# A change to a kernel

A Trainium2 kernel in raw Bass. Each change is traced through the code before it is run; then its result is given, and at the end why.

## The inputs

From the reference program:

~~~python
D_MODEL = 1024
BATCH = 1
SEQ = 2048
DEPTH = 1
HEAD_DIM = 64
RET_WIDTH = D_MODEL // 4
RET_HEADS = RET_WIDTH // HEAD_DIM
RET_CHUNK = 128
CONV_WIDTH = D_MODEL // 4
CONV_K = 3
NSA_WIDTH = D_MODEL // 2
NSA_HEADS = NSA_WIDTH // HEAD_DIM
NSA_KV_GROUPS = 2
NSA_HPG = NSA_HEADS // NSA_KV_GROUPS
NSA_KV_WIDTH = NSA_KV_GROUPS * HEAD_DIM
CMP_LEN = 32
CMP_STRIDE = 16
SLC_LEN = 64
SLC_TOPK = 8
SLC_QBLOCK = 32
WIN_LEN = 256
WIN_QBLOCK = 128
MIX_WIDTH = RET_WIDTH + CONV_WIDTH + NSA_WIDTH
D_FF = 4 * D_MODEL
XPOS_BASE = 10000.0
EPS = 1e-6
NEG_INF = -1e30
FORCE_BONUS = 1e4
IN_WIDTHS = (RET_WIDTH,) * 4 + (CONV_WIDTH,) * 3 + (NSA_WIDTH,) + (NSA_KV_WIDTH,) * 6 + (3 * NSA_HEADS,)
IN_WIDTH = sum(IN_WIDTHS)
kernel_name = 'hybrid_retnet_shortconv_nsa_block'
_drawn_inputs = setup_inputs
def setup_inputs(seed: int = 0) -> dict:
    key = jax.random.key(seed)
    ks = jax.random.split(key, 18)
    f32 = jnp.float32
    def nrm(k, shape, scale):
        return jax.random.normal(k, shape, f32) * scale
    return {
        'x': nrm(ks[0], (BATCH, SEQ, D_MODEL), 1.0),
        'norm_mix': 1.0 + nrm(ks[1], (DEPTH, D_MODEL), 0.05),
        'w_in': nrm(ks[2], (DEPTH, D_MODEL, IN_WIDTH), D_MODEL ** -0.5),
        'conv_w': nrm(ks[3], (DEPTH, CONV_K, CONV_WIDTH), CONV_K ** -0.5),
        'nsa_q_norm': 1.0 + nrm(ks[4], (DEPTH, HEAD_DIM), 0.05),
        'nsa_k_norm': 1.0 + nrm(ks[5], (DEPTH, HEAD_DIM), 0.05),
        'cmp_pe_k': nrm(ks[6], (DEPTH, CMP_LEN, HEAD_DIM), 0.1),
        'cmp_w1_k': nrm(ks[7], (DEPTH, CMP_LEN * HEAD_DIM, HEAD_DIM), (CMP_LEN * HEAD_DIM) ** -0.5),
        'cmp_w2_k': nrm(ks[8], (DEPTH, HEAD_DIM, HEAD_DIM), HEAD_DIM ** -0.5),
        'cmp_pe_v': nrm(ks[9], (DEPTH, CMP_LEN, HEAD_DIM), 0.1),
        'cmp_w1_v': nrm(ks[10], (DEPTH, CMP_LEN * HEAD_DIM, HEAD_DIM), (CMP_LEN * HEAD_DIM) ** -0.5),
        'cmp_w2_v': nrm(ks[11], (DEPTH, HEAD_DIM, HEAD_DIM), HEAD_DIM ** -0.5),
        'w_out': nrm(ks[12], (DEPTH, MIX_WIDTH, D_MODEL), MIX_WIDTH ** -0.5),
        'norm_mlp': 1.0 + nrm(ks[13], (DEPTH, D_MODEL), 0.05),
        'w_up': nrm(ks[14], (DEPTH, D_MODEL, D_FF), D_MODEL ** -0.5),
        'w_down': nrm(ks[15], (DEPTH, D_FF, D_MODEL), D_FF ** -0.5),
    }
def setup_inputs(seed=0):
    import zlib
    import numpy as np
    out = dict(_drawn_inputs(seed))
    spreads = {}
    factors = {'nsa_q_norm': 8.0, 'nsa_k_norm': 8.0, 'cmp_pe_k': 8.0, 'cmp_pe_v': 3.375}
    for name, (base, spread) in spreads.items():
        noise = np.random.default_rng([zlib.crc32(name.encode()), seed]).standard_normal(out[name].shape)
        drawn = base * np.exp(spread * noise) if base else spread * noise
        out[name] = jnp.asarray(drawn.astype(out[name].dtype))
    for name, factor in factors.items():
        out[name] = (out[name] * factor).astype(out[name].dtype)
    return out
~~~

## The kernel

This version passes the check below. Parts that the changes do not touch are left out, as marked.

~~~python
from contextlib import ExitStack
import numpy as np
import concourse.bass as bass
from concourse import mybir
ALU = mybir.AluOpType
ACT = mybir.ActivationFunctionType
F32 = mybir.dt.float32
F32R = mybir.dt.float32r
BF16 = mybir.dt.bfloat16
AX_X = mybir.AxisListType.X
P = 128
BANK = 512
EPS = 1e-6
class Space:
    def __init__(self, nc, stack, phase):
        self.nc, self.stack, self.phase = nc, stack, phase
    def sb(self, name, shape, dt=F32):
        return self.stack.enter_context(self.nc.sbuf_tensor(f"{self.phase}_{name}", shape, dt))
    def ps(self, name, shape, dt=F32):
        return self.stack.enter_context(self.nc.psum_tensor(f"{self.phase}_{name}", shape, dt))
    def sem(self, name):
        return self.stack.enter_context(self.nc.semaphore(f"{self.phase}_{name}"))
    def sems(self, name, n):
        return [self.sem(f"{name}{i}") for i in range(n)]
def projection_phase(nc, x, norm_mix, w_in, identity, z):
    S, D = x.shape
    N = w_in.shape[1]
    KT = D // P
    HALVES = 2
    TT = S // P // HALVES
    NB = 9
    BW = N // NB
    RING = 3
    GB = D // BANK
    ZR = 4
    XR = 4
# ... lines 37 to 40 left out
        ident = m.sb("ident", [P, P])
        gain = m.sb("gain", [P, D])
        neg_half = m.sb("neg_half", [P, 1])
        xt = m.sb("x_tile", [P, XR, D])
        xn = m.sb("x_normed", [P, 2, D])
        squares = m.sb("squares", [P, 2, D], BF16)
        sum_sq = m.sb("sum_sq", [P, 2])
        mean_sq = m.sb("mean_sq", [P, 2])
        rstd = m.sb("rstd", [P, 2])
        h_hi = m.sb("hT_hi", [P, KT, TT * P], F32R)
        h_lo = m.sb("hT_lo", [P, KT, TT * P], F32R)
        w_raw = m.sb("w_raw", [P, RING, KT, BW])
        w_hi = m.sb("w_hi", [P, RING, KT, BW], F32R)
        w_lo = m.sb("w_lo", [P, RING, KT, BW], F32R)
        z_out = m.sb("z_out", [P, ZR, BW])
        tp = [m.ps(f"transposed{i}", [P, BANK]) for i in range(2 * GB)]
        acc = [m.ps(f"acc{i}", [P, BANK]) for i in range(ZR)]
        const_in = m.sem("const_in")
        const_set = m.sem("const_set")
        x_in = m.sems("x_in", XR)
        squared = m.sem("squared")
        mean_done = m.sem("mean_done")
        rstd_done = m.sem("rstd_done")
        normed = m.sem("normed")
        transposed = m.sem("transposed")
        hi_done = m.sem("hi_done")
        lo_done = m.sem("lo_done")
        w_loaded = m.sems("w_loaded", RING)
        w_hi_done = m.sem("w_hi_done")
        w_lo_done = m.sem("w_lo_done")
        product = m.sem("product")
# ... lines 72 to 74 left out
        block = stack.enter_context(nc.Block())
# ... lines 76 to 80 left out
            def load_w(n, u, col):
                if not isinstance(n, int) or n >= RING:
                    sp.wait_ge(w_lo_done, n - RING + 1)
                sp.dma_start(w_raw[:, u, :, :], w_view[:, :, bass.ds(col, BW)]).then_inc(w_loaded[u], 16)
# ... lines 85 to 114 left out
            def load_x(n):
                if n < HALVES * TT:
                    if n >= XR:
                        act.wait_ge(normed, n - XR + 1)
                    act.dma_start(xt[:, n % XR, :], x[n * P:(n + 1) * P, :]).then_inc(x_in[n % XR], 16)
            def square(n):
                act.wait_ge(x_in[n % XR], 16 * (n // XR + 1))
                if n >= 2:
                    act.wait_ge(mean_done, n - 1)
                nc.scalar.activation(squares[:, n % 2, :], xt[:, n % XR, :], ACT.Square,
                                     accum_out=sum_sq[:, n % 2:n % 2 + 1]).then_inc(squared, 1)
            def high(n):
                act.wait_ge(transposed, n + 1)
                c = n % TT * P
                for g in range(GB):
                    copy = nc.scalar.copy(h_hi[:, 4 * g:4 * g + 4, c:c + P],
                                          tp[n % 2 * GB + g][:, :].rearrange("p (k c) -> p k c", c=P))
                copy.then_inc(hi_done, 1)
# ... lines 133 to 194 left out
            def norm(n):
                b = n % 2
                dve.wait_ge(rstd_done, n + 1)
                if n >= 2:
                    dve.wait_ge(transposed, n - 1)
                nc.vector.scalar_tensor_tensor(
                    out=xn[:, b, :], in0=xt[:, n % XR, :], scalar=rstd[:, b:b + 1], in1=gain[:, :],
                    op0=ALU.mult, op1=ALU.mult).then_inc(normed, 1)
            def low(n):
                dve.wait_ge(hi_done, n + 1)
                c = n % TT * P
                for g in range(GB):
                    sub = nc.vector.tensor_tensor(
                        h_lo[:, 4 * g:4 * g + 4, c:c + P],
                        tp[n % 2 * GB + g][:, :].rearrange("p (k c) -> p k c", c=P),
                        h_hi[:, 4 * g:4 * g + 4, c:c + P].bitcast(F32), ALU.subtract)
                sub.then_inc(lo_done, 1)
# ... lines 212 to 241 left out
            def multiply(n, u, t):
                if t == 0:
                    pe.wait_ge(w_lo_done, n + 1)
                s = t % ZR
                pe.wait_ge(copied, n * TT + (t + 1))
                rows = slice(t * P, (t + 1) * P)
                for k in range(KT):
                    for a, w in ((h_hi, w_hi), (h_lo, w_hi), (h_hi, w_lo)):
                        mm = nc.tensor.matmul(acc[s][:, 0:BW], a[:, k, rows], w[:, u, k, :],
                                              start=k == 0 and a is h_hi and w is w_hi,
                                              stop=k == KT - 1 and w is w_lo)
                mm.then_inc(product, 1)
            def transpose(n):
                pe.wait_ge(normed, n + 1)
                if n >= 2:
                    pe.wait_ge(lo_done, n - 1)
                for k in range(KT):
                    mm = nc.tensor.transpose(tp[n % 2 * GB + k // 4][:, k % 4 * P:k % 4 * P + P],
                                             xn[:, n % 2, k * P:(k + 1) * P], ident[:, :])
                mm.then_inc(transposed, 1)
# ... lines 262 to 293 left out
GROUPS = 2
HPG = 4
NSA_HEADS = GROUPS * HPG
STRIDE, CMP_LEN, SLC_LEN, TOPK = 16, 32, 64, 8
# ... lines 298 to 303 left out
WR = WIN_TILES + 1
QR = 3
# ... lines 306 to 310 left out
        self.ident = m.sb("ident", [P, P])
# ... lines 312 to 330 left out
    S = z.shape[0]
    NT = S // P
# ... lines 333 to 337 left out
        ident = consts.ident
# ... lines 339 to 346 left out
        gain = consts.k_gains
# ... lines 348 to 354 left out
        rstd = m.sb("rstd", [P, GROUPS])
# ... lines 356 to 359 left out
        ident_in = m.sem("ident_in")
# ... lines 361 to 372 left out
        first = m.sem("first_product")
# ... lines 374 to 377 left out
        squares = m.sem("squares")
# ... lines 379 to 384 left out
        block = stack.enter_context(nc.Block())
# ... lines 386 to 555 left out
class Plan:
    def __init__(self, tiles):
        units = tiles * GROUPS
        first = self.front(0) + self.select(0) + self.front(1) + self.selected_maxima(0)
        self.steps = self.prep(0) + merge(first, self.prep(1))
        for u in range(units):
# ... lines 562 to 566 left out
            if u + 2 < units:
                pieces = self.prep(i + 2) if i + 2 < tiles else []
                half = len(pieces) // GROUPS
# ... lines 570 to 622 left out
def mixers_phase(nc, z, tables, consts, cmp_k, cmp_v, mixed_out):
    S = z.shape[0]
    NT = S // P
# ... lines 626 to 628 left out
    RW = RET_HEADS * HEAD
    CW = CC - CB_
    PR = 5
    SR = 4
    LOADS = 5
    with ExitStack() as stack:
        m = Space(nc, stack, "mix")
        ident, ident_bf, ones = consts.ident, consts.ident_bf, consts.ones
# ... lines 637 to 646 left out
        mixed = m.sb("mixed", [P, QR, 2 * RW + NSA_HEADS * HEAD])
# ... lines 648 to 665 left out
        rstd = m.sb("rstd", [P, NSA_HEADS + 2 * GROUPS])
# ... lines 667 to 699 left out
        squared = m.sem("squared")
# ... lines 701 to 704 left out
        normed = m.sem("normed")
# ... lines 706 to 733 left out
        block = stack.enter_context(nc.Block())
# ... lines 735 to 745 left out
        def _(sp):
# ... lines 747 to 776 left out
        def _(pool):
# ... lines 778 to 838 left out
        def _(act):
            for step in plan.steps:
                kind, u = step[0], step[1]
# ... lines 842 to 918 left out
                elif kind == "scores":
# ... lines 920 to 923 left out
                    if step[2] == CMP:
                        ins = nc.scalar.copy(probs[:, p % PR, :], score_ps[n % 2][:, :])
                    else:
                        ins = nc.scalar.activation(probs[:, p % PR, :], score_ps[n % 2][:, :], ACT.Exp)
                    ins.then_inc(score_read, 1)
        @block.vector
        def _(dve):
# ... lines 931 to 941 left out
            for step in plan.steps:
                kind, u = step[0], step[1]
                if kind == "prep":
# ... lines 945 to 977 left out
                    elif piece == "low":
# ... lines 979 to 982 left out
                        nc.vector.tensor_tensor(q_pack[:, :, HEAD:].bitcast(F32R), qn[:, :, :], q_pack[:, :, 0:HEAD],
                                                ALU.subtract).then_inc(packs_ready, 1)
                    elif piece == "read scores":
                        dve.wait_ge(prep_sum, fill_n(i, "scores") + 1)
                        nc.vector.tensor_tensor(ret_scores[:, :, :].rearrange("p h c -> p (h c)"),
                                                prep_ps[:, :], decay[:, :, :].rearrange("p h c -> p (h c)"),
                                                ALU.mult).then_inc(prep_read_dve, 1)
                    elif piece == "read output":
# ... lines 991 to 998 left out
                        nc.vector.tensor_tensor(state[:, :, :], state[:, :, :], bank[:, 1, :, :],
                                                ALU.add).then_inc(prep_read_dve, 1)
                    elif piece == "output sums":
                        dve.wait_ge(o_squared, i + 1)
                        nc.vector.tensor_reduce(o_ssq[:, :], o_sq[:, :, :], AX_X, ALU.add).then_inc(o_ssq_ready, 1)
                elif kind == "compressed":
# ... lines 1005 to 1009 left out
                    nc.vector.tensor_scalar(neg_max[:, CMP, :], top[:, CMP, :], MASKED / 10, -1.0,
                                            ALU.max, ALU.mult).then_inc(cmp_max_ready, 1)
# ... lines 1012 to 1031 left out
                elif kind == "post":
# ... lines 1033 to 1044 left out
                    if branch == CMP:
# ... lines 1046 to 1066 left out
                        nc.vector.tensor_scalar(selection[:, 64:64 + NBLK], chosen[:, :], -1e38, MASKED,
                                                ALU.is_gt, ALU.mult).then_inc(sel_ready, 1)
                        dve.wait_ge(sel_ready, u + 1)
                    else:
# ... lines 1071 to 1074 left out
                        nc.vector.tensor_tensor(weighted[:, :, :], out[:, :, 0:HEAD], bc(weight[:, :], HEAD),
                                                ALU.mult).then_inc(read, 1)
                        dve.wait_ge(read, count)
                        add = nc.vector.tensor_tensor(dst, dst, weighted[:, :, :], ALU.add)
                        if branch == SLC:
                            add.then_inc(nsa_mixed, 1)
# ... lines 1081 to 1084 left out
        def _(pe):
            pe.wait_ge(cleared, 1)
            for step in plan.steps:
                kind, u = step[0], step[1]
# ... lines 1089 to 1164 left out
                elif kind == "select":
                    pe.wait_ge(sel_ready, u + 1)
                    pe.wait_ge(front_read, 2 * u + 2)
                    nc.tensor.transpose(front_ps[:, BANK - P:], selection[:, :], ident[:, :]).then_inc(select_sum, 1)
# ... lines 1169 to 1176 left out
                elif kind == "scores":
# ... lines 1178 to 1182 left out
                    if branch == CMP:
# ... lines 1184 to 1187 left out
                        continue
                    pe.wait_ge(score_read, plan.scores_n[u, branch, "row"] + 1)
                    heads = slice(g * HPG, (g + 1) * HPG)
                    if branch == WIN:
                        ka, kb, cols, qa = ka_w, kb_w, slice(j % WR * P, (j % WR + 1) * P), qa_w
                        mask = {i: causal[:, :], i - 2: beyond[:, :]}.get(j)
                    else:
                        ka, kb, cols, qa = ka_s, kb_s, slice(j * P, (j + 1) * P), qa_s
                        mask = causal[:, :] if j == i else None
                    nc.tensor.matmul(bank[:, :], ka[0:MAX_ROW + 1, g, cols], qa[0:MAX_ROW + 1, qr, heads, :],
                                     start=True, stop=False)
                    mm = nc.tensor.matmul(bank[:, :], kb[:, g, cols], qb[:, qr, heads, :], start=False,
                                          stop=mask is None)
                    if mask is not None:
# ... lines 1202 to 1204 left out
                elif kind == "values":
# ... lines 1206 to 1229 left out
                elif kind == "turn":
                    branch = step[2]
                    pe.wait_ge(lift_done[branch], u + 1)
                    bank = selected_ps[u % 2] if branch == SLC else front_ps
                    for h in range(HPG):
                        mm = nc.tensor.transpose(bank[:, h * VROWS:(h + 1) * VROWS],
# ... lines 1236 to 1408 stand in the diff
    TT = T // P
    GROUPS = S // T
    FB = 2 * P
    FT = FB // P
    NB = FF // FB
    CB = D // BANK
# ... lines 1415 to 1422 stand in the diff
        y = m.sb("y", [P, 2, TT, D])
        xn = m.sb("x_normed", [P, TT, D])
        squares = m.sb("squares", [P, TT, D], BF16)
        sum_sq = m.sb("sum_sq", [P, TT])
        mean_sq = m.sb("mean_sq", [P, TT])
        rstd = m.sb("rstd", [P, TT])
        h_hi = m.sb("hT_hi", [P, KT, T], F32R)
        h_lo = m.sb("hT_lo", [P, KT, T], F32R)
        up_raw = m.sb("up_raw", [P, KT, FB])
        up_hi = m.sb("up_hi", [P, 2, KT, FB], F32R)
        up_lo = m.sb("up_lo", [P, 2, KT, FB], F32R)
        dn_raw = m.sb("down_raw", [P, FT, D])
        dn_hi = m.sb("down_hi", [P, 2, FT, D], F32R)
        dn_lo = m.sb("down_lo", [P, 2, FT, D], F32R)
        relu = m.sb("relu", [P, 2, T])
        f = m.sb("f", [P, 2, T])
        f_hi = m.sb("f_hi", [P, 2, FT, T], F32R)
        f_lo = m.sb("f_lo", [P, 2, FT, T], F32R)
        tp = [m.ps(f"transposed{i}", [P, BANK]) for i in range(GB)]
        up_ps = [m.ps(f"up{i}", [P, BANK]) for i in range(2)]
        acc = [m.ps(f"acc{i}", [P, BANK]) for i in range(AR)]
# ... lines 1444 to 1449 stand in the diff
        rstd_done = m.sem("rstd_done")
        normed = m.sem("normed")
        transposed = m.sem("transposed")
        hi_done = m.sem("hi_done")
        lo_done = m.sem("lo_done")
        up_loaded = m.sem("up_loaded")
        dn_loaded = m.sem("down_loaded")
        up_hi_done = m.sem("up_hi_done")
        dn_hi_done = m.sem("down_hi_done")
        up_lo_done = m.sem("up_lo_done")
        dn_lo_done = m.sem("down_lo_done")
        up_sum = m.sem("up_sum")
        relu_done = m.sem("relu_done")
        f_done = m.sem("f_done")
        f_hi_done = m.sem("f_hi_done")
        f_lo_done = m.sem("f_lo_done")
        dn_sum = m.sem("down_sum")
# ... lines 1467 to 1504 stand in the diff
        @block.gpsimd
        def _(pool):
            pool.sem_inc(up_lo_done, 1)
            pool.sem_inc(dn_lo_done, 1)
            nc.gpsimd.memset(neg_half[:, :], -0.5).then_inc(const_set, 1)
            pool.wait_ge(const_set, 1)
            def split_up(n, b):
                pool.wait_ge(up_hi_done, n + 1)
                nc.gpsimd.tensor_tensor(up_lo[:, b, :, :], up_raw[:, :, :], up_hi[:, b, :, :].bitcast(F32),
                                        ALU.subtract).then_inc(up_lo_done, 1)
            def split_down(n, b):
                pool.wait_ge(dn_hi_done, n + 1)
                nc.gpsimd.tensor_tensor(dn_lo[:, b, :, :], dn_raw[:, :, :], dn_hi[:, b, :, :].bitcast(F32),
                                        ALU.subtract).then_inc(dn_lo_done, 1)
            def root(g):
                if g >= 1:
                    pool.wait_ge(normed, g * TT)
                for t in range(TT):
                    pool.wait_ge(squared, g * TT + t + 1)
                    nc.gpsimd.tensor_scalar(mean_sq[:, t:t + 1], sum_sq[:, t:t + 1], 1.0 / D, EPS,
                                            ALU.mult, ALU.add).then_inc(mean_done, 1)
# ... lines 1526 to 1544 stand in the diff
                act.wait_ge(up_loaded, n * 16 + 16)
                act.wait_ge(up_sum, (n + 1) * FT)
                nc.scalar.copy(up_hi[:, b, :, :], up_raw[:, :, :]).then_inc(up_hi_done, 1)
            def split_down(n, b):
# ... lines 1549 to 1555 stand in the diff
                    act.wait_ge(f_done, k + 1)
                    nc.scalar.activation(relu[:, t % 2, :], up_ps[t % 2][:, :], ACT.Relu).then_inc(relu_done, 1)
                for t in range(FT):
# ... lines 1559 to 1607 stand in the diff
                for t in range(FT):
                    k = n * FT + t
                    dve.wait_ge(relu_done, k + 3)
                    dve.wait_ge(f_lo_done, k + 1)
                    nc.vector.tensor_tensor(f[:, t % 2, :], relu[:, t % 2, :], relu[:, t % 2, :],
                                            ALU.mult).then_inc(f_done, 1)
                for t in range(FT):
                    dve.wait_ge(f_hi_done, n * FT + (t + 1))
                    nc.vector.tensor_tensor(f_lo[:, b, t, :], f[:, t % 2, :], f_hi[:, b, t, :].bitcast(F32),
                                            ALU.subtract).then_inc(f_lo_done, 1)
            def add(n, yb, sums=range(SUMS)):
                for i in sums:
                    tt, c = divmod(i, CB)
                    cols = slice(c * BANK, (c + 1) * BANK)
                    dve.wait_ge(dn_sum, n * SUMS + (2 * SUMS + i + 1))
# ... lines 1623 to 1668 stand in the diff
                pe.wait_ge(up_lo_done, n + 2)
                for t in range(FT):
                    pe.wait_ge(relu_done, n * FT + (t + 1))
                    cols = slice(t * P, (t + 1) * P)
                    for k in range(KT):
                        for w, h in ((up_hi, h_hi), (up_lo, h_hi), (up_hi, h_lo)):
                            mm = nc.tensor.matmul(up_ps[t % 2][:, :], w[:, b, k, cols], h[:, k, :],
# ... lines 1676 to 1720 stand in the diff
    angle = (np.arange(S, dtype=f)[:, None] * inv_freq[None, :]).astype(f)
    cos, sin = np.cos(angle), np.sin(angle)
    rotation = np.stack([np.repeat(cos, 2, axis=1), np.stack([-sin, sin], axis=-1).reshape(S, HEAD)], axis=1)
    log_gamma = np.log(f(1) - f(2) ** (f(-5) - np.arange(RET_HEADS, dtype=f))).astype(f)
    idx = np.arange(P, dtype=f)
    rel = idx[None, :] - idx[:, None]
    scale = f(HEAD ** -0.5)
    decay = np.where(rel[:, None, :] >= 0, np.exp(log_gamma[None, :, None] * np.maximum(rel, 0)[:, None, :]), 0) * scale
    row_decay = np.stack([np.exp(log_gamma[None, :] * (idx[:, None] + 1)),
                          np.exp(log_gamma[None, :] * (P - 1 - idx[:, None])) * scale,
                          np.broadcast_to(np.exp(log_gamma * P)[None, :], (P, RET_HEADS))], axis=1)
    windows = (S - CMP_LEN) // STRIDE + 1
    blocks = S // SLC_LEN
# ... lines 1734 to 1737 left out
    t_blk = (np.arange(S) // SLC_LEN)[:, None]
# ... lines 1739 to 1741 left out
    selection = np.stack([1e4 * forced, eligible, eligible - 1], axis=1)
    block_rows = (np.arange(S)[None, :] // SLC_LEN == np.arange(blocks)[:, None])
    tables = {"identity": np.eye(P), "rotation": rotation, "decay": decay, "row_decay": row_decay,
              "overlap": overlap, "selection": selection, "block_rows": block_rows}
    return {name: np.ascontiguousarray(t, dtype=f) for name, t in tables.items()}
def build_layer(nc, a, out):
    _, S, D = a["x"].shape
    N = a["w_in"].shape[2]
# ... lines 1750 to 1756 stand in the diff
        m = Space(nc, stack, "keys")
        cmp_k = m.sb("cmp_k", [P, GROUPS, P])
        cmp_v = m.sb("cmp_v", [P, GROUPS, HEAD + S // SLC_LEN])
        consts = Constants(m, S, CC - CB_)
        compress_phase(nc, z, [(a["cmp_pe_k"][0], a["cmp_w1_k"][0], a["cmp_w2_k"][0]),
# ... lines 1762 to 1769 stand in the diff
    nc = bacc.Bacc("TRN2", target_bir_lowering=False, num_devices=1)
    assert inputs["x"].shape[0] == 1 and inputs["w_in"].shape[0] == 1
    arrays = {name: np.ascontiguousarray(value) for name, value in inputs.items()}
    arrays.update(shape_tables(*arrays["x"].shape[1:]))
    aps = {name: nc.dram_tensor(f"in_{name}", a.shape, mybir.dt.from_np(a.dtype), kind="ExternalInput").ap()
           for name, a in arrays.items()}
    out = nc.dram_tensor("result", arrays["x"].shape, F32, kind="ExternalOutput").ap()
# ... lines 1777 to 1779 left out
~~~

## The check

Each version is built for the chip and then run in the instruction-level simulator with its race detector on. The run must end, and the outputs must be finite and agree with the reference within bounds. A version can fail by a data race, a semaphore race, a deadlock, NaN or inf, wrong values, a read of memory that it has not written, or a refusal by the build. The simulator fills memory that was never written with NaN and refuses most reads of bytes that still belong to an earlier tile. The race detector takes semaphore waits and drains, with what follows from them, as order. Queue order serves between TensorE's matmuls and transposes, except in the row-tile case below; on another engine it does not order a compute instruction's write after an earlier compute instruction's read, whatever the distance. It also counts as data races, when nothing orders them, two engines on one PSUM bank and 32-partition quadrant, reads included; two matmuls from different row tiles of one tiling mode into one bank and quadrant; and two Pool instructions in which different Q7 cores both read or both write the same 16 partitions, the cores being counted from each operand's start partition. A wait on an engine's compute instruction covers its earlier compute instructions. Most reads of SBUF or PSUM bytes last written under another tensor's name are refused, padding included.

## Change 1, to the kernel above

~~~diff
--- before.py
+++ after.py
@@ -1236,173 +1236,8 @@
                                                  lifted[branch][0:VROWS, h * P:(h + 1) * P],
                                                  ident[0:VROWS, 0:VROWS])
                     mm.then_inc(turn_sum[branch], 1)
-def output_phase(nc, mixed, x, w_out, identity, x2):
+def tail_phase(nc, mixed, x, w_out, norm_mlp, w_up, w_down, identity, out):
     S, D = x.shape
-    M = mixed.shape[1]
-    KT = M // P
-    NT = S // P
-    CB = D // BANK
-    GB = M // BANK
-    with ExitStack() as stack:
-        m = Space(nc, stack, "out")
-        ident = m.sb("ident", [P, P])
-        w_raw = m.sb("w_raw", [P, KT, D])
-        w_hi = m.sb("w_hi", [P, KT, D], F32R)
-        w_lo = m.sb("w_lo", [P, KT, D], F32R)
-        mt = m.sb("mixed", [P, 2, M])
-        xt = m.sb("x", [P, 2, D])
-        t_hi = m.sb("mixedT_hi", [P, 2, KT, P], F32R)
-        t_lo = m.sb("mixedT_lo", [P, 2, KT, P], F32R)
-        tp = [m.ps(f"transposed{i}", [P, BANK]) for i in range(2 * GB)]
-        acc = [m.ps(f"acc{i}", [P, BANK]) for i in range(2 * CB)]
-        ident_in = m.sem("ident_in")
-        w_loaded = m.sems("w_loaded", KT)
-        w_hi_done = m.sem("w_hi_done")
-        w_lo_even = m.sem("w_lo_even")
-        w_lo_odd = m.sem("w_lo_odd")
-        mixed_in = m.sems("mixed_in", 2)
-        x_in = m.sems("x_in", 2)
-        transposed = m.sem("transposed")
-        hi_done = m.sem("hi_done")
-        lo_done = m.sem("lo_done")
-        product = m.sem("product")
-        added = m.sem("added")
-        stored = m.sems("stored", 2)
-        block = stack.enter_context(nc.Block())
-        @block.sync
-        def _(sp):
-            def load_w(k):
-                sp.dma_start(w_raw[:, k, :], w_out[k * P:(k + 1) * P, :]).then_inc(w_loaded[k], 16)
-            sp.dma_start(ident[:, :], identity).then_inc(ident_in, 16)
-            for k in range(2):
-                load_w(k)
-            sp.dma_start(mt[:, 0, :], mixed[0:P, :]).then_inc(mixed_in[0], 16)
-            for k in range(2, KT):
-                load_w(k)
-            for b in range(2):
-                sp.sem_inc(stored[b], 16)
-            def load_mixed(i, b):
-                sp.wait_ge(transposed, i + (b + 1))
-                sp.dma_start(mt[:, b, :], mixed[bass.ds((i + b) * P, P), :]).then_inc(mixed_in[b], 16)
-            def load_x(i, b):
-                sp.wait_ge(stored[b], i * 8 + 16)
-                sp.dma_start(xt[:, b, :], x[bass.ds((i + b) * P, P), :]).then_inc(x_in[b], 16)
-            load_x(0, 0)
-            load_mixed(0, 1)
-            load_x(0, 1)
-            with sp.Fori(0, NT // 2 - 1) as r:
-                for b in range(2):
-                    load_mixed(r * 2 + 2, b)
-                    load_x(r * 2 + 2, b)
-        @block.gpsimd
-        def _(pool):
-            for k in range(0, KT, 2):
-                pool.wait_ge(w_hi_done, k + 1)
-                nc.gpsimd.tensor_tensor(w_lo[:, k, :], w_raw[:, k, :], w_hi[:, k, :].bitcast(F32),
-                                        ALU.subtract).then_inc(w_lo_even, 1)
-        @block.scalar
-        def _(act):
-            def weights_high(k):
-                act.wait_ge(w_loaded[k], 16)
-                nc.scalar.copy(w_hi[:, k, :], w_raw[:, k, :]).then_inc(w_hi_done, 1)
-            act.sem_inc(hi_done, 2)
-            def high(i, b):
-                act.wait_ge(transposed, i + (b + 3))
-                act.wait_ge(product, i + (b + 1))
-                for q in range(GB):
-                    copy = nc.scalar.copy(t_hi[:, b, 4 * q:4 * q + 4, :],
-                                          tp[b * GB + q][:, :].rearrange("p (k c) -> p k c", c=P))
-                copy.then_inc(hi_done, 1)
-            def store(i, b):
-                act.wait_ge(added, i + (b + 3))
-                act.dma_start(x2[bass.ds((i + b) * P, P), :], xt[:, b, :]).then_inc(stored[b], 16)
-            weights_high(0)
-            weights_high(1)
-            high(0, 0)
-            for k in range(2, KT):
-                weights_high(k)
-            with act.Fori(0, NT // 2 - 1) as r:
-                high(r * 2, 1)
-                store(r * 2, 0)
-                high(r * 2 + 2, 0)
-                store(r * 2, 1)
-            high(NT - 2, 1)
-            store(NT - 2, 0)
-            store(NT - 2, 1)
-            for b in range(2):
-                act.wait_ge(stored[b], 16 * (NT // 2 + 1))
-        @block.vector
-        def _(dve):
-            def low(i, b):
-                dve.wait_ge(hi_done, i + (b + 3))
-                for q in range(GB):
-                    sub = nc.vector.tensor_tensor(t_lo[:, b, 4 * q:4 * q + 4, :],
-                                                  tp[b * GB + q][:, :].rearrange("p (k c) -> p k c", c=P),
-                                                  t_hi[:, b, 4 * q:4 * q + 4, :].bitcast(F32), ALU.subtract)
-                sub.then_inc(lo_done, 1)
-            def add(i, b):
-                dve.wait_ge(product, i + (b + 3))
-                dve.wait_ge(x_in[b], i * 8 + 16)
-                for c in range(CB):
-                    cols = slice(c * BANK, (c + 1) * BANK)
-                    ins = nc.vector.tensor_tensor(xt[:, b, cols], xt[:, b, cols], acc[b * CB + c][:, :], ALU.add)
-                ins.then_inc(added, 1)
-            dve.sem_inc(lo_done, 2)
-            dve.sem_inc(added, 2)
-            for k in range(1, KT, 2):
-                dve.wait_ge(w_hi_done, k + 1)
-                nc.vector.tensor_tensor(w_lo[:, k, :], w_raw[:, k, :], w_hi[:, k, :].bitcast(F32),
-                                        ALU.subtract).then_inc(w_lo_odd, 1)
-                if k == 1:
-                    low(0, 0)
-            with dve.Fori(0, NT - 2, 2) as i:
-                low(i, 1)
-                add(i, 0)
-                low(i + 2, 0)
-                add(i, 1)
-            low(NT - 2, 1)
-            add(NT - 2, 0)
-            add(NT - 2, 1)
-        @block.tensor
-        def _(pe):
-            def transpose(i, b):
-                pe.wait_ge(mixed_in[b], i * 8 + 16)
-                pe.wait_ge(lo_done, i + (b + 1))
-                for k in range(KT):
-                    mm = nc.tensor.transpose(tp[b * GB + k // 4][:, k % 4 * P:k % 4 * P + P],
-                                             mt[:, b, k * P:(k + 1) * P], ident[:, :])
-                mm.then_inc(transposed, 1)
-            def multiply(i, b, order=[(c, k) for c in range(CB) for k in range(KT)]):
-                pe.wait_ge(lo_done, i + (b + 3))
-                pe.wait_ge(added, i + (b + 1))
-                for c, k in order:
-                    if order is by_weights and c == 0:
-                        pe.wait_ge((w_lo_even, w_lo_odd)[k % 2], k // 2 + 1)
-                    for a, w in ((t_hi, w_hi), (t_lo, w_hi), (t_hi, w_lo)):
-                        mm = nc.tensor.matmul(acc[b * CB + c][:, :], a[:, b, k, :],
-                                              w[:, k, c * BANK:(c + 1) * BANK],
-                                              start=k == 0 and a is t_hi and w is w_hi,
-                                              stop=k == KT - 1 and w is w_lo)
-                mm.then_inc(product, 1)
-            pe.wait_ge(ident_in, 16)
-            pe.sem_inc(transposed, 2)
-            pe.sem_inc(product, 2)
-            transpose(0, 0)
-            by_weights = [(c, k) for k in range(KT) for c in range(CB)]
-            multiply(0, 0, by_weights)
-            transpose(0, 1)
-            transpose(2, 0)
-            multiply(0, 1)
-            with pe.Fori(2, NT - 2, 2) as i:
-                transpose(i, 1)
-                multiply(i, 0)
-                transpose(i + 2, 0)
-                multiply(i, 1)
-            transpose(NT - 2, 1)
-            multiply(NT - 2, 0)
-            multiply(NT - 2, 1)
-def mlp_phase(nc, x2, norm_mlp, w_up, w_down, identity, out):
-    S, D = x2.shape
     FF = w_up.shape[1]
     KT = D // P
     T = BANK
@@ -1415,8 +1250,15 @@
     GB = D // BANK
     SUMS = TT * CB
     AR = 4
+    OB = w_out.shape[0] // FB
+    STEP = NB + OB
+    assert w_out.shape[0] == D and OB == 4 and NB % 2 == 0
+    def mixing(g, j):
+        return j if g == 0 else STEP * (g - 1) + OB + NB - 1 + j
+    def falling(g, c):
+        return STEP * g + OB + c if c < NB - 1 or g == GROUPS - 1 else STEP * (g + 1) + OB - 1
     with ExitStack() as stack:
-        m = Space(nc, stack, "mlp")
+        m = Space(nc, stack, "tail")
         ident = m.sb("ident", [P, P])
         gain = m.sb("gain", [P, D])
         neg_half = m.sb("neg_half", [P, 1])
@@ -1444,6 +1286,8 @@
         const_in = m.sem("const_in")
         const_set = m.sem("const_set")
         y_in = m.sems("y_in", 2)
+        mixed_in = m.sem("mixed_in")
+        gain_in = m.sem("gain_in")
         y_out = m.sems("y_out", 2)
         squared = m.sem("squared")
         mean_done = m.sem("mean_done")
@@ -1467,38 +1311,61 @@
         added = m.sem("added")
         up_view = w_up.rearrange("(k p) f -> p k f", p=P)
         dn_view = w_down.rearrange("(k p) n -> p k n", p=P)
+        out_view = w_out.rearrange("(k p) n -> p k n", p=P)
         block = stack.enter_context(nc.Block())
         @block.sync
         def _(sp):
             def load_y(g):
                 b = g % 2
                 sp.wait_ge(y_out[b], 16 * (g // 2 + 1))
-                sp.dma_start(y[:, b, :, :], x2[g * T:(g + 1) * T, :].rearrange("(t p) d -> p t d", p=P))\
+                sp.dma_start(y[:, b, :, :], x[g * T:(g + 1) * T, :].rearrange("(t p) d -> p t d", p=P))\
                     .then_inc(y_in[b], 16)
+            def load_mixed(g):
+                if g >= 1:
+                    sp.wait_ge(transposed, 2 * TT * g)
+                sp.dma_start(xn[:, :, :], mixed[g * T:(g + 1) * T, :].rearrange("(t p) d -> p t d", p=P))\
+                    .then_inc(mixed_in, 16)
             def store_y(g):
-                sp.wait_ge(added, (g + 1) * NB * SUMS + AR)
+                sp.wait_ge(added, (falling(g, NB - 1) + 1) * SUMS + AR)
                 sp.dma_start(out[g * T:(g + 1) * T, :].rearrange("(t p) d -> p t d", p=P), y[:, g % 2, :, :])\
                     .then_inc(y_out[g % 2], 16)
+            def load_up(n, c):
+                sp.wait_ge(up_lo_done, n + 1)
+                sp.dma_start(up_raw[:, :, :], up_view[:, :, bass.ds(c * FB, FB)]).then_inc(up_loaded, 16)
+            def load_down(n, c, view=dn_view):
+                sp.wait_ge(dn_lo_done, n + 1)
+                sp.dma_start(dn_raw[:, :, :], view[:, bass.ds(c * FT, FT), :]).then_inc(dn_loaded, 16)
             AHEAD = 3
+            load_mixed(0)
             sp.dma_start(ident[:, :], identity).then_inc(const_in, 16)
-            sp.dma_start(gain[:, :], norm_mlp.partition_broadcast(P)).then_inc(const_in, 16)
+            load_down(0, 0, out_view)
             for b in range(2):
                 sp.sem_inc(y_out[b], 16)
             load_y(0)
-            def load_w(n, c):
-                sp.wait_ge(up_lo_done, n + 1)
-                sp.dma_start(up_raw[:, :, :], up_view[:, :, bass.ds(c * FB, FB)]).then_inc(up_loaded, 16)
-                sp.wait_ge(dn_lo_done, n + 1)
-                sp.dma_start(dn_raw[:, :, :], dn_view[:, bass.ds(c * FT, FT), :]).then_inc(dn_loaded, 16)
+            sp.dma_start(gain[:, :], norm_mlp.partition_broadcast(P)).then_inc(gain_in, 16)
+            load_up(0, 0)
+            for j in range(1, OB):
+                load_down(j, j, out_view)
             for g in range(GROUPS):
-                for c in range(AHEAD):
-                    load_w(g * NB + c, c)
+                load_down(falling(g, 0), 0)
+                for c in range(1, AHEAD):
+                    load_up(g * NB + c, c)
+                    load_down(falling(g, c), c)
                 if g > 0:
                     store_y(g - 1)
                 if g + 1 < GROUPS:
                     load_y(g + 1)
-                with sp.Fori(0, NB - AHEAD) as r:
-                    load_w(r + (g * NB + AHEAD), r + AHEAD)
+                    load_mixed(g + 1)
+                with sp.Fori(0, NB - 1 - AHEAD) as r:
+                    load_up(r + (g * NB + AHEAD), r + AHEAD)
+                    load_down(r + (falling(g, 0) + AHEAD), r + AHEAD)
+                load_up(g * NB + NB - 1, NB - 1)
+                if g + 1 < GROUPS:
+                    load_down(mixing(g + 1, 0), 0, out_view)
+                    load_up((g + 1) * NB, 0)
+                    for j in range(1, OB):
+                        load_down(mixing(g + 1, j), j, out_view)
+                load_down(falling(g, NB - 1), NB - 1)
             store_y(GROUPS - 1)
             sp.wait_ge(y_out[0], 16 * (GROUPS // 2 + 1))
             sp.wait_ge(y_out[1], 16 * (GROUPS // 2 + 1))
@@ -1526,19 +1393,26 @@
                     pool.wait_ge(mean_done, g * TT + t + 1)
                     nc.gpsimd.tensor_tensor(rstd[:, t:t + 1], mean_sq[:, t:t + 1], neg_half[:, :],
                                             ALU.pow).then_inc(rstd_done, 1)
+            split_down(0, 0)
+            split_up(0, 0)
+            for j in range(1, OB):
+                split_down(j, j % 2)
             root(0)
             for g in range(GROUPS):
                 with pool.Fori(0, NB - 2, 2) as c:
                     for b in range(2):
-                        split_up(c + (g * NB + b), b)
-                        split_down(c + (g * NB + b), b)
-                n = (g + 1) * NB - 2
-                split_up(n, 0)
-                split_down(n, 0)
+                        split_down(c + (falling(g, 0) + b), b)
+                        split_up(c + (g * NB + b + 1), 1 - b)
+                split_down(falling(g, NB - 2), 0)
+                split_up(g * NB + NB - 1, 1)
+                if g + 1 < GROUPS:
+                    split_down(mixing(g + 1, 0), 1)
+                    split_up((g + 1) * NB, 0)
+                    for j in range(1, OB):
+                        split_down(mixing(g + 1, j), (j + 1) % 2)
+                split_down(falling(g, NB - 1), 1)
                 if g + 1 < GROUPS:
                     root(g + 1)
-                split_up(n + 1, 1)
-                split_down(n + 1, 1)
         @block.scalar
         def _(act):
             def split_up(n, b):
@@ -1549,7 +1423,7 @@
                 act.wait_ge(dn_loaded, n * 16 + 16)
                 act.wait_ge(dn_sum, (n + 1) * SUMS)
                 nc.scalar.copy(dn_hi[:, b, :, :], dn_raw[:, :, :]).then_inc(dn_hi_done, 1)
-            def relu_and_hi(n, b):
+            def relu_and_hi(n, before, b):
                 for t in range(FT):
                     k = n * FT + t
                     act.wait_ge(up_sum, k + (2 * FT + 1))
@@ -1559,49 +1433,66 @@
                     k = n * FT + t
                     act.wait_ge(f_done, k + 3)
                     if t == 0:
-                        act.wait_ge(dn_sum, (n + 1) * SUMS)
+                        act.wait_ge(dn_sum, before * SUMS + 2 * SUMS)
                     nc.scalar.copy(f_hi[:, b, t, :], f[:, t % 2, :]).then_inc(f_hi_done, 1)
             act.sem_inc(up_sum, 2 * FT)
             act.sem_inc(dn_sum, 2 * SUMS)
-            def square(g):
-                act.wait_ge(y_in[g % 2], 16 * (g // 2 + 1))
+            def square(g, t):
+                act.wait_ge(added, mixing(g, OB - 1) * SUMS + AR + (t + 1) * CB)
                 if g >= 1:
                     act.wait_ge(mean_done, g * TT)
-                for t in range(TT):
-                    nc.scalar.activation(squares[:, t, :], y[:, g % 2, t, :], ACT.Square,
-                                         accum_out=sum_sq[:, t:t + 1]).then_inc(squared, 1)
-            def high(g, t):
-                act.wait_ge(transposed, g * TT + t + 1)
+                nc.scalar.activation(squares[:, t, :], y[:, g % 2, t, :], ACT.Square,
+                                     accum_out=sum_sq[:, t:t + 1]).then_inc(squared, 1)
+            def high(n, t):
+                act.wait_ge(transposed, n * TT + t + 1)
                 for q in range(GB):
                     copy = nc.scalar.copy(h_hi[:, 4 * q:4 * q + 4, t * P:(t + 1) * P],
                                           tp[q][:, :].rearrange("p (k c) -> p k c", c=P))
                 copy.then_inc(hi_done, 1)
-            square(0)
+            high(0, 0)
+            high(0, 1)
+            split_down(0, 0)
+            high(0, 2)
+            high(0, 3)
             split_up(0, 0)
+            for j in range(1, OB):
+                split_down(j, j % 2)
             for t in range(TT):
-                high(0, t)
-            split_down(0, 0)
+                square(0, t)
+            high(1, 0)
+            high(1, 1)
+            split_down(falling(0, 0), 0)
+            high(1, 2)
+            high(1, 3)
             for g in range(GROUPS):
                 with act.Fori(0, NB - 2, 2) as c:
                     for b in range(2):
                         n = c + (g * NB + b)
                         split_up(n + 1, 1 - b)
-                        relu_and_hi(n, b)
-                        split_down(n + 1, 1 - b)
+                        relu_and_hi(n, c + (falling(g, 0) + b - 1), b)
+                        split_down(c + (falling(g, 0) + b + 1), 1 - b)
                 n = (g + 1) * NB - 2
-                if g + 1 < GROUPS:
-                    square(g + 1)
                 split_up(n + 1, 1)
-                relu_and_hi(n, 0)
-                split_down(n + 1, 1)
-                relu_and_hi(n + 1, 1)
-                if g + 1 < GROUPS:
-                    split_up(n + 2, 0)
-                    high(g + 1, 0)
-                    high(g + 1, 1)
-                    split_down(n + 2, 0)
-                    high(g + 1, 2)
-                    high(g + 1, 3)
+                relu_and_hi(n, falling(g, NB - 4) + 1, 0)
+                if g + 1 == GROUPS:
+                    split_down(falling(g, NB - 1), 1)
+                    relu_and_hi(n + 1, falling(g, NB - 3) + 1, 1)
+                    continue
+                split_down(mixing(g + 1, 0), 1)
+                relu_and_hi(n + 1, falling(g, NB - 3) + 1, 1)
+                split_up(n + 2, 0)
+                for t in range(TT):
+                    high(2 * (g + 1), t)
+                for j in range(1, OB):
+                    split_down(mixing(g + 1, j), (j + 1) % 2)
+                split_down(falling(g, NB - 1), 1)
+                for t in range(TT):
+                    square(g + 1, t)
+                high(2 * (g + 1) + 1, 0)
+                high(2 * (g + 1) + 1, 1)
+                split_down(falling(g + 1, 0), 0)
+                high(2 * (g + 1) + 1, 2)
+                high(2 * (g + 1) + 1, 3)
         @block.vector
         def _(dve):
             def square_and_lo(n, b):
@@ -1623,46 +1514,61 @@
                     dve.wait_ge(added, n * SUMS + (i + 1))
                     nc.vector.tensor_tensor(y[:, yb, tt, cols], acc[i % AR][:, :], y[:, yb, tt, cols],
                                             ALU.add).then_inc(added, 1)
+            def of_tile(t):
+                return range(t * CB, (t + 1) * CB)
             dve.sem_inc(f_done, 2)
             dve.sem_inc(relu_done, 2)
             dve.sem_inc(f_lo_done, 2)
             dve.sem_inc(added, AR)
-            dve.wait_ge(const_in, 32)
-            def norm(g):
-                if g >= 1:
-                    dve.wait_ge(transposed, g * TT)
-                for t in range(TT):
-                    dve.wait_ge(rstd_done, g * TT + t + 1)
-                    nc.vector.scalar_tensor_tensor(
-                        out=xn[:, t, :], in0=y[:, g % 2, t, :], scalar=rstd[:, t:t + 1],
-                        in1=gain[:, :], op0=ALU.mult, op1=ALU.mult).then_inc(normed, 1)
-            def low(g, t):
-                dve.wait_ge(hi_done, g * TT + t + 1)
+            dve.wait_ge(gain_in, 16)
+            def norm(g, t):
+                dve.wait_ge(transposed, 2 * TT * g + TT)
+                dve.wait_ge(rstd_done, g * TT + t + 1)
+                nc.vector.scalar_tensor_tensor(
+                    out=xn[:, t, :], in0=y[:, g % 2, t, :], scalar=rstd[:, t:t + 1],
+                    in1=gain[:, :], op0=ALU.mult, op1=ALU.mult).then_inc(normed, 1)
+            def low(n, t):
+                dve.wait_ge(hi_done, n * TT + t + 1)
                 for q in range(GB):
                     part = h_hi[:, 4 * q:4 * q + 4, t * P:(t + 1) * P]
                     sub = nc.vector.tensor_tensor(h_lo[:, 4 * q:4 * q + 4, t * P:(t + 1) * P],
                                                   tp[q][:, :].rearrange("p (k c) -> p k c", c=P),
                                                   part.bitcast(F32), ALU.subtract)
                 sub.then_inc(lo_done, 1)
-            norm(0)
+            def mix_and_norm(g, n):
+                yb = g % 2
+                dve.wait_ge(y_in[yb], 16 * (g // 2 + 1))
+                for j in range(OB - 1):
+                    add(mixing(g, j), yb)
+                last = mixing(g, OB - 1)
+                add(last, yb, range(0, 3 * CB))
+                norm(g, 0)
+                add(last, yb, of_tile(3))
+                norm(g, 1)
+                for t in range(TT):
+                    low(2 * g + 1, t)
+                    if n is not None:
+                        add(n, 1 - yb, of_tile(t))
+                    if t + 2 < TT:
+                        norm(g, t + 2)
             for t in range(TT):
                 low(0, t)
+            mix_and_norm(0, None)
             for g in range(GROUPS):
                 square_and_lo(g * NB, 0)
                 with dve.Fori(0, NB - 2, 2) as c:
                     for b in range(2):
-                        n = c + (g * NB + b)
-                        square_and_lo(n + 1, 1 - b)
-                        add(n, g % 2)
-                n = (g + 1) * NB - 2
-                if g + 1 < GROUPS:
-                    norm(g + 1)
-                square_and_lo(n + 1, 1)
+                        square_and_lo(c + (g * NB + b + 1), 1 - b)
+                        add(c + (falling(g, 0) + b), g % 2)
+                square_and_lo((g + 1) * NB - 1, 1)
+                if g + 1 == GROUPS:
+                    add(falling(g, NB - 2), g % 2)
+                    add(falling(g, NB - 1), g % 2)
+                    continue
                 for t in range(TT):
-                    if g + 1 < GROUPS:
-                        low(g + 1, t)
-                    half = t % 2
-                    add(n + t // 2, g % 2, range(half * SUMS // 2, (half + 1) * SUMS // 2))
+                    low(2 * (g + 1), t)
+                    add(falling(g, NB - 2), g % 2, of_tile(t))
+                mix_and_norm(g + 1, falling(g, NB - 1))
         @block.tensor
         def _(pe):
             def up(n, b):
@@ -1676,45 +1582,66 @@
                                                   start=k == 0 and w is up_hi and h is h_hi,
                                                   stop=k == KT - 1 and h is h_lo)
                     mm.then_inc(up_sum, 1)
-            def transpose(g, t):
-                pe.wait_ge(normed, g * TT + t + 1)
-                if g * TT + t >= 1:
-                    pe.wait_ge(lo_done, g * TT + t)
+            def transpose(n, t):
+                if n % 2:
+                    pe.wait_ge(normed, n // 2 * TT + t + 1)
+                else:
+                    pe.wait_ge(mixed_in, 16 * (n // 2 + 1))
+                if n * TT + t >= 1:
+                    pe.wait_ge(lo_done, n * TT + t)
                 for k in range(KT):
                     mm = nc.tensor.transpose(tp[k // 4][:, k % 4 * P:k % 4 * P + P],
                                              xn[:, t, k * P:(k + 1) * P], ident[:, :])
                 mm.then_inc(transposed, 1)
-            def down(n, b, sums=range(SUMS)):
+            def products(n, b, hi, lo, first, sums):
                 pe.wait_ge(dn_lo_done, n + 2)
-                pe.wait_ge(f_lo_done, n * FT + (FT + 2))
                 for i in sums:
                     tt, c = divmod(i, CB)
                     pe.wait_ge(added, n * SUMS + (i + 1))
                     for k in range(FT):
-                        for a, w in ((f_hi, dn_hi), (f_lo, dn_hi), (f_hi, dn_lo)):
-                            mm = nc.tensor.matmul(acc[i % AR][:, :], a[:, b, k, tt * P:(tt + 1) * P],
+                        for a, w in ((hi, dn_hi), (lo, dn_hi), (hi, dn_lo)):
+                            mm = nc.tensor.matmul(acc[i % AR][:, :], a[:, first + k, tt * P:(tt + 1) * P],
                                                   w[:, b, k, c * BANK:(c + 1) * BANK],
-                                                  start=k == 0 and a is f_hi and w is dn_hi,
+                                                  start=k == 0 and a is hi and w is dn_hi,
                                                   stop=k == FT - 1 and w is dn_lo)
                     mm.then_inc(dn_sum, 1)
-            pe.wait_ge(const_in, 32)
+            def down(n, c, b, sums=range(SUMS)):
+                pe.wait_ge(f_lo_done, c * FT + (FT + 2))
+                products(n, b, f_hi[:, b, :, :], f_lo[:, b, :, :], 0, sums)
+            def mix(g, j):
+                if j == 0:
+                    pe.wait_ge(lo_done, 2 * TT * g + TT)
+                n = mixing(g, j)
+                products(n, n % 2, h_hi, h_lo, j * FT, range(SUMS))
+            pe.wait_ge(const_in, 16)
             for t in range(TT):
                 transpose(0, t)
+            for j in range(OB):
+                mix(0, j)
+            for t in range(TT):
+                transpose(1, t)
             for g in range(GROUPS):
-                pe.wait_ge(lo_done, (g + 1) * TT)
+                pe.wait_ge(lo_done, (2 * g + 2) * TT)
                 up(g * NB, 0)
                 with pe.Fori(0, NB - 2, 2) as c:
                     for b in range(2):
                         n = c + (g * NB + b)
                         up(n + 1, 1 - b)
-                        down(n, b)
+                        down(c + (falling(g, 0) + b), n, b)
                 n = (g + 1) * NB - 2
                 up(n + 1, 1)
+                if g + 1 == GROUPS:
+                    down(falling(g, NB - 2), n, 0)
+                    down(falling(g, NB - 1), n + 1, 1)
+                    continue
                 for t in range(TT):
-                    if g + 1 < GROUPS:
-                        transpose(g + 1, t)
-                    half = t % 2
-                    down(n + t // 2, t // 2, range(half * SUMS // 2, (half + 1) * SUMS // 2))
+                    transpose(2 * (g + 1), t)
+                    down(falling(g, NB - 2), n, 0, range(t * CB, (t + 1) * CB))
+                for j in range(OB):
+                    mix(g + 1, j)
+                for t in range(TT):
+                    transpose(2 * (g + 1) + 1, t)
+                    down(falling(g, NB - 1), n + 1, 1, range(t * CB, (t + 1) * CB))
 def shape_tables(S, D):
     f = np.float32
     inv_freq = (f(1) / (f(10000) ** np.linspace(0, 1, HEAD // 2, dtype=f))).astype(f)
@@ -1750,7 +1677,6 @@
     x = a["x"][0]
     z = nc.dram_tensor("z_scratch", (S, N), F32, kind="Internal").ap()
     mixed = nc.dram_tensor("mixed_scratch", (S, a["w_out"].shape[1]), F32, kind="Internal").ap()
-    x2 = nc.dram_tensor("x2_scratch", (S, D), F32, kind="Internal").ap()
     ident = a["identity"]
     projection_phase(nc, x, a["norm_mix"][0], a["w_in"][0], ident, z)
     with ExitStack() as stack:
@@ -1762,8 +1688,7 @@
                                (a["cmp_pe_v"][0], a["cmp_w1_v"][0], a["cmp_w2_v"][0])],
                        a["conv_w"][0], a["nsa_q_norm"][0], a["nsa_k_norm"][0], a, consts, cmp_k, cmp_v)
         mixers_phase(nc, z, a, consts, cmp_k, cmp_v, mixed)
-    output_phase(nc, mixed, x, a["w_out"][0], ident, x2)
-    mlp_phase(nc, x2, a["norm_mlp"][0], a["w_up"][0], a["w_down"][0], ident, out[0])
+    tail_phase(nc, mixed, x, a["w_out"][0], a["norm_mlp"][0], a["w_up"][0], a["w_down"][0], ident, out[0])
 def kernel(**inputs):
     import concourse.bacc as bacc
     from concourse.bass_utils import run_bass_kernel_spmd
~~~

### Trace

1. The diff, hunk by hunk.
   - `output_phase` and `mlp_phase` become one `tail_phase`. The old SBUF tiles, `tp`/`acc` banks and semaphores of `output_phase` go.
   - `OB`, `STEP`, `mixing` and `falling` number the weight blocks that share `dn_raw/dn_hi/dn_lo`.
   - New semaphores are `mixed_in` and `gain_in`. `out_view` is new.
   - SP: `load_y` reads `x`, `load_mixed` fills `xn`, and `load_up` and `load_down` are separated.
   - Pool: the split order changes, with `root(g+1)` last.
   - ACT: `square` goes per tile and gated on `added`. `high` has two passes per group. `relu_and_hi` gets `before`.
   - DVE: `norm(g, t)`, `low(n, t)`, `mix_and_norm`.
   - PE: `transpose(n, t)`, `products`, `mix`, and `down(n, c, b)`.
   - `build_layer`: `x2` goes.

2. Numbering. TT=4, GROUPS=4, NB=16, FT=2, CB=2, SUMS=8, AR=4, OB=4, STEP=20. `mixing(0,j)` is 0..3. `falling(0,0..14)` is 4..18, `mixing(1,j)` is 19..22 and `falling(0,15)` is 23. Group 1 falls at 24..38, mixing 2 is 39..42, and `falling(1,15)` is 43. The last group is 64..79. All of 0..79 occurs once. Slots: 18 in 0, 19 in 1 (`(j + 1) % 2` for j=0), 23 in 1 and 24 in 0, so slot is always n%2.

3. Do all queues take the blocks in that order?
   - SP: 0; 1..3; 4, 5, 6; the Fori of 12 trips gives 7..18; 19; 20..22; 23.
   - ACT: 0; 1..3; 4; the loop body gives 5..18; 19; 20..22; 23; then 24 inside the next `high` calls.
   - Pool: 0; 1..3; loop 4..17; 18; 19; 20..22; 23.
   - PE: mix 0..3; loop 4..17; 18 by tiles; mix 19..22; 23 by tiles.
   - DVE adds: the same.

   Up blocks: load 0, 1, 2, 3..14, 15, 16; ACT and Pool agree. The two single raw buffers are each reloaded only after `dn_lo_done >= n+1` or its up twin, meaning block n-1 is split. That wait also covers the ACT copy through `dn_hi_done`.

4. Can SP block on something it must itself feed? `load_mixed(1)` waits `transposed` 8, the end of the second pass of group 0. That pass needs, among others, blocks 0..4, up block 0, `y` and `gain`, all issued earlier. `load_down(6)` before it needs `split_down(5)`, in the first ACT trip after `relu_and_hi(0)`; that needs up blocks 0 and 1, block 5 and the second pass, whose loads are all issued before it. `store_y(0)` waits 24*8+4 = 196, reached by the adds of block 23, needing loads already issued. No cycle appears here.

5. `dn_hi` slot reuse: ACT waits `dn_sum >= (n+1)*8`, with 16 preset, so products n-2 are complete. For n=23 that is block 21, and for 24 it is 22. PE completes matmuls in program order, by the Trainium skill's page on TensorE, so the count stands for every earlier read.

6. `f_hi` reuse: the wait is `before*8+16`, products below `before` done. In the loop chunk cc has `before = falling(g,0)+cc-1`; the slot's former user is cc-2, block falling(g,0)+cc-2. At g=1, cc=0, `before` is 23 and the former user was 18. At cc=1 it is 24 and the former user was 23, exactly covered. Chunk 14: 17 against block 16. Chunk 15: 18 against block 17. `f_lo` is written only behind `f_hi_done`, so it inherits this.

7. Does anything read or overwrite `xn` out of order? `load_mixed(g)` lands, transposes wait `mixed_in` 16*(g+1), `norm` waits `transposed >= 8g+4`, and the second pass waits `normed`. The next load waits 8(g+1). Since loads are separated by these waits, `mixed_in` never has two DMAs in flight. This handoff is closed at each end.

8. `h_hi`/`h_lo`: `high(1,0)` overwrites what `mix(0,*)` reads. It waits `transposed` 5, an increment PE issues after the last mix matmul. `high(2,0)` waits 9, after `up(15)`. `high(3,0)` waits 13, after mix(1). `mix` waits `lo_done` 8g+4 and `up` waits 8g+8. The `tp` banks: `transpose(n,t)` waits `lo_done >= 4n+t`, so the former tile was read by ACT and then DVE.

9. PSUM `acc`: product i waits `added >= 8n+i+1` with 4 preset, so the sum four earlier is added. Eight sums per block keep i%4 in step. Banks: 2 `tp`, 2 `up_ps`, 4 `acc`, eight in all. In `products`, `hi` is passed as one object, so `a is hi` starts exactly one matmul per sum, and `first + k` picks rows 2j, 2j+1 against the `out_view` block j.

10. `y`: DVE adds `w_out` sums into `x`, and ACT squares tile t after `mixing(g,3)*8+4+2(t+1)`: for g=0, 30, which is sums 24 and 25 done. `norm` reads `y` behind `rstd_done`, which descends from `squared` and thus from those adds. Later adds on the tile follow that same chain, so the ACT read is ordered. Consecutive adds to a tile are eight sums apart, and the wait on `added` covers four back. DVE drain alone is not relied on; the Trainium skill's page on VectorE denies that it makes same-engine reads safe.

11. Is there a cycle in `mix_and_norm(1, 23)`? DVE runs adds 19..21, 22 (i 0..5), `norm(1,0)`, tile 3, and `norm(1,1)`. `norm(1,0)` needs only square t=0; Pool's `mean_done` and `rstd` lines sit inside the same t loop. Pool reaches `root(1)` after split 23, whose ACT half needs products 21 and precedes `square`. PE then runs transpose(3,0) and block 23 tile 0, which needs sums 4 and 5 of block 22: already added. Tile 2 needs sums 0 and 1 of block 23, added after `low(3,0)`. DVE's `low(3,0)` needs `high(3,0)`, directly after the squares. ACT's `split_down(24)` between highs needs `load_down(24)`, SP's next command after block 23, and products 22. All advance.

12. The group seam before it: transpose(2,t) and block 18 tile t alternate with DVE `low(2,t)` and add tile t. ACT reaches `high(2,0)` after `split_up(16)`, which needs `up(14)` and `load_up(16)`. SP issues that after `load_down(19)`, which waits for split 18. Pool gives 18, 15 up, 19, 16 up, matching ACT. This holds.

13. The ends. Group 3: Pool 78, up 63, 79; ACT `split_down(79,1)` needs products 77. The final store waits 80*8+4 = 644 = 4+640. `y_out[0]` reaches 48 after stores 0 and 2. `const_in` now has ident alone and PE waits 16; `gain_in` gates DVE. `load_y(2)` waits 32 on `y_out[0]`, after store 0.

14. Preset semaphores: `dn_sum` is preset by ACT, and PE's first increment follows ACT's block 0 copy through Pool, so presets precede it. SBUF allocations are unchanged in shape; `output_phase` tiles are only removed. `mixed` crosses the same kind of phase boundary as before.

15. Forecast: no fault was found. The riskiest access is `xn` shared by the DMA and `norm`, closed by `dve.wait_ge(transposed, 2 * TT * g + TT)` and `sp.wait_ge(transposed, 2 * TT * g)`. The remaining doubt is a slip in the interleaving at the group seams.

Verdict before the run: it passes the check (chance of passing: 90 in 100).

### Result

The version passed the check. It also gave the right result on a Trainium2 chip.

## Why change 1 passed

A near version failed with a semaphore race:

~~~text
SemaphoreRace: PE (I-20049) waits for semaphore $194 tail_const_in >= 16, which can be met by SP (I-17290) (incremented it to 16) and also by SP (I-17297) (incremented it to 32): on hardware the wait may pass after either.
~~~

From that version to this one:

~~~diff
--- before.py
+++ after.py
@@ -1288,4 +1288,5 @@
         y_in = m.sems("y_in", 2)
         mixed_in = m.sem("mixed_in")
+        gain_in = m.sem("gain_in")
         y_out = m.sems("y_out", 2)
         squared = m.sem("squared")
@@ -1342,5 +1343,5 @@
                 sp.sem_inc(y_out[b], 16)
             load_y(0)
-            sp.dma_start(gain[:, :], norm_mlp.partition_broadcast(P)).then_inc(const_in, 16)
+            sp.dma_start(gain[:, :], norm_mlp.partition_broadcast(P)).then_inc(gain_in, 16)
             load_up(0, 0)
             for j in range(1, OB):
@@ -1520,5 +1521,5 @@
             dve.sem_inc(f_lo_done, 2)
             dve.sem_inc(added, AR)
-            dve.wait_ge(const_in, 32)
+            dve.wait_ge(gain_in, 16)
             def norm(g, t):
                 dve.wait_ge(transposed, 2 * TT * g + TT)
~~~

The easiest place to break was the constant loads. This change moves the `gain` load off the start of the SP queue, behind `load_y(0)`, and lets PE begin transposing once the identity, of the two constants, has landed: `pe.wait_ge(const_in, 16)`. That wait is sound only if one DMA can raise `const_in` to 16.

In the near version both loads raised `const_in`. The message names the PE wait for `tail_const_in >= 16` and two SP increments, to 16 and to 32, either of which can meet it. The two SP instructions are the `ident` and `gain` loads, the only ones that raise `const_in` in that version; the lines that differ move `gain` to `gain_in`. The deciding rule, that a wait must not be open to different increments that nothing orders, is the message's. The Trainium skill's DMA page gives the chip's reason: each DMA adds 16 in pieces as its engines finish, so two in flight can fill a count together while neither has fully landed.

Here `.then_inc(gain_in, 16)` leaves `ident` as the only increment of `const_in`, and DVE waits for `gain` with `dve.wait_ge(gain_in, 16)`. Another new handoff, `xn`, holds because `dve.wait_ge(transposed, 2 * TT * g + TT)` and `sp.wait_ge(transposed, 2 * TT * g)` put each writer after the transposes that read it.

The trace in hindsight. The forecast was right. Step 13 decided the constant loads: "`const_in` now has ident alone and PE waits 16; `gain_in` gates DVE". It did not spell out the shared-semaphore hazard, and step 15 ranked `xn` as the riskiest access instead.

Step 10 is false as worded at "Consecutive adds to a tile are eight sums apart": a tile takes two adjacent sums, on different columns, and adds to the same columns are eight apart between neighbouring blocks of one group but 40 apart from block 18 to block 23 and 16 apart from block 22 to block 24. Its conclusion holds, since the gap on the same columns is never below eight and the wait covers four back.

The pass settles step 15's doubt about the group seams for the simulator; the chip result was also right. Steps 2 and 9 take NB=16 and AR=4 from shapes and printed constants.

To carry over. When a change lets one consumer start after the first of two DMAs that shared a semaphore, check that each DMA has its own semaphore, or that the second DMA's increment is ordered after the first's or after the wait, because a wait for 16 can otherwise be met by either.
